# A change to a kernel

A Trainium2 kernel in Tile. Each change is traced through the code before it is run; then its result is given, and at the end why.

## The inputs

From the reference program:

~~~python
D_MODEL = 1024
BATCH = 1
SEQ = 512
DEPTH = 1
D_BRANCH = 512
N_BRANCHES = 3
EPS = 1e-6
GMLP_CHUNK = 128
GMLP_GROUPS = 4
GMLP_GDIM = D_BRANCH // GMLP_GROUPS
GLA_HEADS = 4
GLA_DK = D_BRANCH // 2 // GLA_HEADS
GLA_DV = D_BRANCH // GLA_HEADS
GLA_GATE_RANK = 16
GLA_GATE_TAU = 16.0
GLA_CHUNK = 64
DSA_HEADS = 4
DSA_HDIM = D_BRANCH // DSA_HEADS
DSA_IDX_HEADS = 4
DSA_IDX_DIM = 64
DSA_QBLOCK = 128
DSA_TOPK_MAX = 256
N_BUCKETS = 32
MAX_DISTANCE = 128
N_GROUPS = 4
EXPERTS_PER_GROUP = 4
N_EXPERTS = N_GROUPS * EXPERTS_PER_GROUP
D_EXPERT = 256
TOPK_IN_GROUP = 2
IN_SIZES = (
    D_BRANCH, D_BRANCH,
    GLA_HEADS * GLA_DK, GLA_HEADS * GLA_DK,
    GLA_HEADS * GLA_DV, GLA_HEADS * GLA_DV,
    GLA_GATE_RANK,
    DSA_HEADS * DSA_HDIM, DSA_HEADS * DSA_HDIM, DSA_HEADS * DSA_HDIM,
    DSA_IDX_HEADS * DSA_IDX_DIM, DSA_IDX_DIM, DSA_IDX_HEADS,
    N_BRANCHES * D_MODEL,
)
N_IN = sum(IN_SIZES)
kernel_name = "hybrid_gmlp_gla_dsa_hier_moe"
~~~

The reference program's inputs, by name, type and shape:

~~~text
x: float32 [1, 512, 1024]
c: float32 [1, 1024]
w_mod: float32 [1, 1024, 6144]
b_mod: float32 [1, 6144]
g_norm1: float32 [1, 1024]
g_norm2: float32 [1, 1024]
w_in: float32 [1, 1024, 7508]
gmlp_ln_g: float32 [1, 512]
gmlp_ln_b: float32 [1, 512]
gmlp_w_s: float32 [1, 4, 128, 128]
gmlp_b_s: float32 [1, 4, 128]
gla_w_gate2: float32 [1, 16, 256]
gla_b_gate: float32 [1, 256]
gla_norm_g: float32 [1, 128]
dsa_qnorm_g: float32 [1, 128]
dsa_knorm_g: float32 [1, 128]
rel_bias: float32 [32, 4]
w_branch: float32 [1, 3, 512, 1024]
b_branch_gate: float32 [1, 3, 1024]
w_out: float32 [1, 1024, 1024]
w_group: float32 [1, 1024, 4]
b_group: float32 [1, 4]
w_router: float32 [1, 1024, 16]
b_router: float32 [1, 16]
w_exp_gate: float32 [1, 16, 1024, 256]
w_exp_up: float32 [1, 16, 1024, 256]
w_exp_down: float32 [1, 16, 256, 1024]
~~~

## The kernel

This version passes the check below. Parts that the changes do not touch are left out, as marked.

~~~python
import math
from contextlib import ExitStack
from types import SimpleNamespace
import numpy as np
import concourse.bass as bass
import concourse.tile as tile
from concourse import mybir
from concourse.bass import ds
from concourse._compat import with_exitstack
FT = mybir.dt.float32
FR = mybir.dt.float32r
I32 = mybir.dt.int32
AF = mybir.ActivationFunctionType
OP = mybir.AluOpType
AX = mybir.AxisListType
PSUM = bass.MemoryType.PSUM
DRAM = bass.MemoryType.DRAM
S = 512
D = 1024
NT = 4
EPS = 1e-6
TOPK = 128
NEG = -1e30
OFF = -3e38
TILES_T = (["sp", "iq0", "iq1"] + [f"gq{i}" for i in range(2)] + [f"gk{i}" for i in range(2)]
           + [f"au{i}" for i in range(4)] + [f"ga{i}" for i in range(24)])
COLS = {"au": 0, "av": 512, "gq": 1024, "gk": 1280, "gv": 1536, "gr": 2048, "lr": 2560, "dq": 2576,
        "dk": 3088, "dv": 3600, "iq": 4112, "ik": 4368, "iw": 4432, "ga": 4436}
TOK = [n + str(i) for n in ("gv", "gr", "av", "dq", "dk", "dv") for i in range(2)]
C_IOTA, C_TOK, C_KC, C_KT, C_KE, C_KO, C_LST = 0, 128, 132, 181, 229, 278, 327
C_END = 455
LV = [1, 2, 4, 8, 16, 32, 64]
def constants():
# ... lines 34 to 39 left out
        same = blk[:, None] == blk[None, :]
# ... lines 41 to 67 left out
    oh = (np.arange(32)[:, None] == bucket[::-1][None, :]).astype(np.float32)
    return np.eye(128, dtype=np.float32), c, neg, oh, tl
def lay_out(a):
    f = {k: np.ascontiguousarray(v) for k, v in a.items()}
# ... lines 72 to 98 left out
    o["w_mod"] = f["w_mod"][0]
    o["b_mod"] = f["b_mod"]
    o["g_norm2"] = f["g_norm2"]
    o["lnv"] = np.concatenate([f["gmlp_ln_g"], f["gmlp_ln_b"], f["gmlp_b_s"].reshape(1, 512)], 1)
    o["gnorm"] = f["gla_norm_g"]
    o["w_s"] = f["gmlp_w_s"][0]
    o["wg2"] = f["gla_w_gate2"][0]
    o["bg2"] = f["gla_b_gate"]
    o["rel"] = f["rel_bias"]
    o["w_branch"] = f["w_branch"][0]
    o["w_out"] = f["w_out"][0]
    o["wr"] = np.concatenate([f["w_group"][0], np.zeros((D, 7), np.float32), f["w_router"][0]], 1)
    o["br"] = np.concatenate([f["b_group"], np.full((1, 7), OFF, np.float32), f["b_router"]], 1)
    o["w_eg"] = f["w_exp_gate"][0]
    o["w_eu"] = f["w_exp_up"][0]
    o["w_ed"] = f["w_exp_down"][0]
    return o
PV_G1, PV_SH, PV_SC, PV_BG, PV_Q, PV_K, PV_C, PV_G2 = 0, 8, 16, 24, 48, 49, 50, 58
def bcast(ap, n, off=0, p=128):
    return bass.AP(tensor=ap.tensor, offset=ap.offset + off, ap=[[0, p], [1, n]])
class Weave:
    def __init__(self):
        self.q, self.t, self.n = [], 0, 0
    def start(self, gen, delay=0):
        self.q.append((self.t + delay, self.n, gen))
        self.n += 1
    def tick(self):
        due = sorted(e for e in self.q if e[0] <= self.t)
        self.q = [e for e in self.q if e[0] > self.t]
        for _, n, g in due:
            d = next(g, None)
            if d is not None:
                self.q.append((self.t + d, n, g))
        self.t += 1
    def drain(self):
        while self.q:
            self.tick()
@with_exitstack
def trunk(ctx: ExitStack, tc: tile.TileContext, I, out, dbg=None):
    nc = tc.nc
    dbg = dbg or {}
    def dump(name, ap):
        if name in dbg:
            nc.sync.dma_start(dbg[name], ap)
    V, A, G, T, SY = nc.vector, nc.scalar, nc.gpsimd, nc.tensor, nc.sync
    consts = ctx.enter_context(tc.tile_pool(name="consts", bufs=1))
    dram = ctx.enter_context(tc.tile_pool(name="dram", bufs=1, space=DRAM))
    pmm = ctx.enter_context(tc.tile_pool(name="pmm", bufs=3, space=PSUM))
    pms = ctx.enter_context(tc.tile_pool(name="pms", bufs=5, space=PSUM))
    sm = ctx.enter_context(tc.tile_pool(name="sm", bufs=2))
    ph1 = ExitStack()
    def pool(name, st=ph1, bufs=1, side="left"):
        return st.enter_context(tc.tile_pool(name=name, bufs=bufs, side=side, reuse_waits="tile"))
    bt_ = pool("bt_", ctx)
    bp = pool("bp")
    sp_ = pool("sp_", bufs=9)
    wps = ExitStack()
    mp = pool("mp", wps)
    ws = pool("ws", wps, bufs=4)
    hps = ExitStack()
    c1 = pool("c1", hps)
    hp = pool("hp", hps, side="right")
    ctx.enter_context(tc.manual_schedule())
    BUFS = {"Y": 2, "YB": 2, "MG": 2, "T1": 1, "T2": 1, "T3": 1, "E": 2}
    def bank(name="ms"):
        return (pmm if name == "mm" else pms).tile([128, 512], FT, name="bank_" + name)
    def sml(name="s"):
        return sp_.tile([128, 512], FT, name=name, tag="s")
    def big(tag, name, dt=FT, n=2048):
        return {"Y": bp, "YB": mp, "T1": mp, "T2": mp}.get(tag, bt_).tile([128, n], dt, name=name, tag=tag, bufs=BUFS[tag])
    def pair(tag, name):
        return [big(tag, name + x, FR).rearrange("p (k t) -> p k t", k=4) for x in "hl"]
    def mm3(o, l, r, first, last):
        for i, (a, b) in enumerate(((0, 0), (0, 1), (1, 0))):
            T.matmul(o, l[a], r[b], start=first and i == 0, stop=last and i == 2)
    def rsqrt(dst, src, scale, n):
        t = sm.tile([128, n], FT, name="rs_t", tag="rs_t", bufs=3)
        V.tensor_scalar(t, src, scale, EPS, OP.mult, OP.add)
        G.tensor_tensor(dst, t, mhalf[:, 0:n], OP.pow)
    def split(hi, lo, src, eng=None, scale=None):
        if scale is None:
            A.activation(hi, src, AF.Copy)
            (eng or V).tensor_tensor(lo, src, hi.bitcast(FT), OP.subtract)
        else:
            A.activation(hi, src, AF.Copy, scale=scale)
            V.scalar_tensor_tensor(lo, src, scale, hi.bitcast(FT), OP.mult, OP.subtract)
    ident = consts.tile([128, 128], FT, name="ident")
    pv = consts.tile([128, 66], FT, name="pv")
    A.dma_start(pv, I["pv"])
    A.dma_start(ident, I["id"])
    mhalf = consts.tile([128, 16], FT, name="mhalf")
    ones_c = consts.tile([128, 128], FT, name="ones_c")
    G.memset(mhalf, -0.5)
    G.memset(ones_c, 1.0)
    xt_ = [big("T3", "xa"), big("E", "xb")]
    xts = [xt_[ti // 2][:, (ti % 2) * 1024:(ti % 2) * 1024 + 1024] for ti in range(NT)]
    for ti in range(NT):
        SY.dma_start(xts[ti], I["x"][ti * 128:(ti + 1) * 128])
    wmr, first_raw = [], {}
    def load_mod(dc):
        t = big(("Y", "YB")[dc % 2], "wmod").rearrange("p (k h c) -> p k h c", k=8, h=2)
        a = I["w_mod"]
        for h in range(2):
            SY.dma_start(t[:, :, h, :], bass.AP(tensor=a.tensor, offset=a.offset + dc * 128 + 1024 * h,
                                                ap=[[8 * 6144, 128], [6144, 8], [1, 128]]))
        wmr.append(t)
    def load_unit(src, k):
        raw = ws.tile([128, 1024], FT, name="raw", bufs=3)
        SY.dma_start(raw.rearrange("p (k c) -> p k c", k=k), src)
        return raw
    def split_unit(raw, k, hl=None, eng=None):
        hi, lo = hl or (ws.tile([128, 1024], FR, name="whi"), ws.tile([128, 1024], FR, name="wlo"))
        split(hi, lo, raw, eng)
        return [t.rearrange("p (k c) -> p k c", k=k) for t in (hi, lo)]
    def first_load(i):
        first_raw[i] = load_unit(I["w_t"][i].rearrange("p (k c) -> p k c", k=8), 8)
    mgt = [big("MG", f"mg_{i}", FR) for i in range(2)]
    fu = {}
    def first_split(i):
        hl = None if i < 4 else [mgt[j][:, (i - 4) * 1024:(i - 3) * 1024] for j in range(2)]
        fu[i] = split_unit(first_raw[i], 8, hl, G)
    load_mod(0)
    first_load(0)
    load_mod(1)
    first_load(1)
    th = sm.tile([128, 8], FT, name="c_th")
    A.activation(th, pv[:, PV_C:PV_C + 8], AF.Tanh, scale=0.5)
    c_act = consts.tile([128, 8], FT, name="c_act")
    V.scalar_tensor_tensor(th, th, 1.0, pv[:, PV_C:PV_C + 8], OP.add, OP.mult)
    V.tensor_scalar(c_act, th, 0.5, None, OP.mult)
    bsc = consts.tile([128, 8], FT, name="bsc")
    V.tensor_scalar(bsc, pv[:, PV_SC:PV_SC + 8], 1.0, None, OP.add)
    bgh = consts.tile([128, 24], FT, name="bgh")
    V.tensor_scalar(bgh, pv[:, PV_BG:PV_BG + 24], 0.5, None, OP.mult)
    gqk = consts.tile([128, 1], FT, name="gqk")
    V.tensor_tensor(gqk, pv[:, PV_Q:PV_Q + 1], pv[:, PV_K:PV_K + 1], OP.mult)
    hT = [hp.tile([128, 8, 512], FR, name="hTh"), hp.tile([128, 8, 512], FR, name="hTl")]
    xnT = [big("T1", "xnT0").rearrange("p (k t) -> p k t", k=4), big("T2", "xnT1").rearrange("p (k t) -> p k t", k=4)]
    ss = sm.tile([128, 4], FT, name="ss", bufs=1)
    rstd = sm.tile([128, 4], FT, name="rstd1", bufs=1)
    for ti in range(NT):
        scr = big("E", "scr", n=1024)
        A.activation(scr, xts[ti], AF.Square, accum_out=ss[:, ti:ti + 1])
        rsqrt(rstd[:, ti:ti + 1], ss[:, ti:ti + 1], 1.0 / D, 1)
        V.tensor_scalar(xts[ti], xts[ti], rstd[:, ti:ti + 1], None, OP.mult)
    def x_t(dc):
        b = bank()
        for ti in range(NT):
            T.transpose(b[:, ti * 128:(ti + 1) * 128], xts[ti][:, dc * 128:(dc + 1) * 128], ident)
        def evac():
            if dc % 2 or dc > 3:
                A.activation(xnT[dc // 4][:, dc % 4], b, AF.Copy)
            else:
                V.tensor_copy(xnT[dc // 4][:, dc % 4], b)
        return evac
    mods_ = {}
    def mod_gemv(dc):
# ... lines 256 to 267 left out
    def mod_apply(dc):
        md = mods_.pop(dc)
        mc = sm.tile([128, 2], FT, name="mc", bufs=3)
        V.tensor_scalar(mc[:, 0:1], md[:, 0:1], pv[:, PV_SH + dc:PV_SH + dc + 1], None, OP.add)
        V.tensor_scalar(mc[:, 1:2], md[:, 1:2], bsc[:, dc:dc + 1], pv[:, PV_G1 + dc:PV_G1 + dc + 1], OP.add, OP.mult)
        hf = sml("hf")
        A.activation(hf, xnT[dc // 4][:, dc % 4], AF.Identity, bias=mc[:, 0:1], scale=mc[:, 1:2])
        split(hT[0][:, dc], hT[1][:, dc], hf)
    sb = {}
    def first_mm(i, dc):
        if i not in sb:
            sb[i] = bank("mm" if i < 3 else "ms")
        mm3(sb[i], [x[:, dc] for x in fu[i]], [x[:, dc] for x in hT], dc == 0, dc == 7)
    def first_c(dc):
        n = min(2 * (dc + 1), 6)
        for i in range(n):
            for d in (range(dc + 1) if i >= n - 2 and dc < 3 else (dc,)):
                first_mm(i, d)
    loads = [(load_mod, 2), (first_load, 2), (first_load, 3), (load_mod, 3), (first_load, 4), (first_load, 5), (load_mod, 4),
             (load_mod, 5), (load_mod, 6), (load_mod, 7)]
    for dc in range(9):
        for _ in range((3, 3, 2, 1, 1, 0, 0, 0, 0)[dc]):
# ... lines 290 to 294 left out
        if dc < 8:
            mod_gemv(dc)
        ev = [x_t(i) for i in {1: (3, 4), 2: (5,), 3: (6,), 4: (7,)}.get(dc, ())]
        if dc == 0:
            first_split(0)
# ... lines 300 to 308 left out
    TLr = c1.tile([128, 1280], FR, name="TLr")
    tl0 = big("E", "tl0")
    SY.dma_start(tl0, I["tl"])
    mk = c1.tile([128, 768], mybir.dt.uint8, name="mk")
    masks = [mk[:, 128 * i:128 * (i + 1)] for i in range(6)]
    neg0 = c1.tile([128, 128], FT, name="neg0")
# ... lines 315 to 319 left out
    gnb = c1.tile([128, 128], FT, name="gnb")
    SY.dma_start(gnb, bcast(I["gnorm"], 128))
    t5 = sml("t5")
    relt = sm.tile([32, 4], FT, name="relt", bufs=1)
    SY.dma_start(t5[0:32, :], I["t5"])
    SY.dma_start(relt, I["rel"])
    u_d = dram.tile([4, 640], FT, name="u_d")
    m_d = dram.tile([128, 4, 640], FT, name="m_d")
    mod_d = dram.tile([2, 1024], FT, name="mod_d")
    wv = Weave()
    R = SimpleNamespace()
    sc_t = [None]
    bg = []
    def fill(n):
        for _ in range(min(n, len(bg))):
            bg.pop(0)()
# ... lines 336 to 338 left out
    def add_units(lst):
        i0 = len(units)
        units.extend(lst)
        return list(range(i0, len(units)))
    def prefetch(upto_split, upto_load, maxs=1):
        while pos_["load"] < min(upto_load, len(units)) and pos_["load"] < pos_["split"] + 3:
            u = pos_["load"]
            uraw[u] = load_unit(*units[u][1:3])
            pos_["load"] += 1
        n = 0
        while pos_["split"] < min(upto_split, pos_["load"]) and n < maxs:
            u = pos_["split"]
            kind, src, k = units[u][:3]
# ... lines 352 to 357 left out
    def need(us):
        while us and pos_["split"] <= us[-1]:
            prefetch(us[-1] + 1, us[-1] + 3)
    rounds_per_tick = [1]
    def chunk(us, fn):
        need(us)
        wv.tick()
        fn()
        n, u = 0, us[-1] + 1
        while u < len(units) and n < 2:
            n += units[u][0] == "w"
            u += 1
        prefetch(u, u + 3)
        fill(rounds_per_tick[0])
    def job_t(name, evac):
        us = add_units([("w", I["w_t"][TILES_T.index(name)].rearrange("p (k c) -> p k c", k=8), 8)])
        def run():
            b = bank("mm")
            for hf in range(2):
                def go(hf=hf):
                    g = usplit[us[0]]
                    for kt in range(4 * hf, 4 * hf + 4):
                        mm3(b, [x[:, kt] for x in g], [x[:, kt] for x in hT], kt == 0, kt == 7)
                chunk(us, go)
            evac(b)
        jobs.append(run)
    def job_m(name, evac):
        i = 2 * TOK.index(name)
        us = add_units([("w", I["w_m"][i + q].rearrange("p (k c) -> p k c", k=4), 4) for q in range(2)])
        def run():
            for j in range(2):
                b = bank("mm")
                for t in range(2):
                    def go(t=t):
                        g = [usplit[u] for u in us]
                        ti = 2 * j + t
                        for kt in range(8):
                            mm3(b[:, t * 256:t * 256 + 256], [x[:, kt, ti * 128:(ti + 1) * 128] for x in hT],
                                [x[:, kt % 4] for x in g[kt // 4]], kt == 0, kt == 7)
                    chunk(us, go)
                evac(b.rearrange("p (t c) -> p t c", t=2), j)
        jobs.append(run)
    def job_a(hf, kt, q, fn):
        a = I["w_mod"]
        src = bass.AP(tensor=a.tensor, offset=a.offset + kt * 6144 + 2048 + 2048 * hf + 1024 * q, ap=[[8 * 6144, 128], [1, 1024]])
        add_units([(fn, src.rearrange("p (k c) -> p k c", k=1), 1)])
    def job_f(fn):
        jobs.append(fn)
    def go_all():
        while jobs:
            jobs.pop(0)()
    def indexer():
# ... lines 410 to 423 left out
        V.tensor_copy(gqk_t[:, 1, 0], sb[5])
        yield 1
        wv.start(gate_decay(gaug))
        iwb = bank()
        for ti in range(NT):
            T.transpose(iwb[:, 4 * ti:4 * ti + 4], iwT[32:36, ti * 128:(ti + 1) * 128], ident[32:36, 32:36])
        iw = c1.tile([128, 16], FT, name="iw")
# ... lines 431 to 435 left out
        uz = sm.tile([4, 128], FT, name="uz", bufs=1)
# ... lines 437 to 439 left out
        SY.dma_start(m_d, bass.AP(tensor=u_d.tensor, offset=u_d.offset, ap=[[0, 128], [640, 4], [1, 640]]))
        yield 2
        lst = []
        for ti in (1, 2, 3):
            wd = 128 * (ti + 1)
            sc = c1.tile([128, wd], FT, name=f"sc{ti}")
            sc_t.append(sc)
            for h in range(4):
# ... lines 448 to 458 left out
                if h % 2:
                    yield 1
            dg = sc[:, ti * 128:(ti + 1) * 128]
            G.affine_select(dg, dg, [[-1, 128]], OP.is_ge, -1e38, base=0, channel_multiplier=1)
            def rnd(sc=sc, r=0):
                m8 = sm.tile([128, 8], FT, name="m8", bufs=4)
                V.max(m8, sc)
                V.match_replace(sc, m8, sc, -3e38)
                if r == TOPK // 8 - 1:
                    V.tensor_scalar(sc, sc, -3e38, NEG, OP.not_equal, OP.mult)
            for r in range(TOPK // 8):
                lst.append((r, ti, rnd))
        for r, _, f in sorted(lst, key=lambda a: (a[0], a[1])):
            bg.append(lambda f=f, r=r: f(r=r))
    gqk_t = big("T1", "gqkT").rearrange("p (a h t) -> p a h t", a=2, h=2)
    st = {}
    def gate_decay(gaug):
        ghl = big("E", "ghl", FR).rearrange("p (a t c) -> p a t c", a=2, t=4)
        st["ghl"] = ghl
        ms = []
# ... lines 479 to 494 left out
        dump("ghl", ghl.bitcast(FT))
        yield None
    def gla():
        ghl, gv, sg, yb = st["ghl"], st["gv"], st["sg"], st["yb"]
# ... lines 499 to 512 left out
        def scale_qk(E, lv, half):
            B = (LV + [128, 256])[lv]
            e5 = E.rearrange("p (n u b) -> p n u b", u=2, b=B)
            for u in range(2):
                src = gqk_t[:, 1 - u, half].rearrange("p (n u b) -> p n u b", u=2, b=B)
                (V if u else G).tensor_tensor(e5[:, :, u, :], e5[:, :, u, :], src[:, :, u, :], OP.mult)
        def decay(E, grp, hc, ti):
            b = bank()
            parts = [(0, 512, grp * 512)]
            if grp and ti % 2:
                parts = [(0, 384, 512), (384, 128, 1024)]
            for o, n, c0 in parts:
                for k in range(2):
                    T.matmul(b[:, o:o + n], ghl[:, k, ti, hc], TLr[:, c0:c0 + n], start=k == 0, stop=k == 1)
            A.activation(E[:, :, ti * 128:(ti + 1) * 128], b.rearrange("p (l t) -> p l t", l=4), AF.Exp)
        def finish(half, AD, AO1, AO2):
            yts = []
            for q in range(2):
# ... lines 531 to 541 left out
                oss = sm.tile([128, 4], FT, name="oss")
# ... lines 543 to 546 left out
                ors = sm.tile([128, 4], FT, name="ors")
# ... lines 548 to 553 left out
                yts.append(yt)
                yield 1
            yield 1
            for q in range(2):
                b = bank()
                for ti in range(NT):
                    T.transpose(b[:, ti * 128:(ti + 1) * 128], yts[q][:, ti * 128:(ti + 1) * 128], ident)
                split(yb[0][:, 2 * half + q], yb[1][:, 2 * half + q], b)
                yield 1
        for half in range(2):
            hc = slice(half * 128, half * 128 + 128)
            AD = [c1.tile([128, 512], FT, name=f"AD{q}") for q in range(2)]
            AO1 = [c1.tile([128, 512], FT, name=f"AO1{q}") for q in range(2)]
            AO2 = [c1.tile([128, 256], FT, name=f"AO2{q}") for q in range(2)]
            for q in range(2):
                G.memset(AD[q], 0.0)
            for grp in range(2):
                E = big("E", "E").rearrange("p (l t) -> p l t", l=4)
                for ti in range(2):
                    decay(E, grp, hc, ti)
                yield 1
                for ti in range(2, 4):
                    decay(E, grp, hc, ti)
                if grp == 0:
                    for q in range(2):
                        pairs(AD, q, 0, gqk_t[:, 1, half], gqk_t[:, 0, half], 0)
                yield 1
                scale_qk(E[:, 0], 4 * grp, half)
                scale_qk(E[:, 1], 4 * grp + 1, half)
                yield 1
                for l in range(4):
                    lv = 4 * grp + l
                    if l + 2 < 4:
                        scale_qk(E[:, l + 2], lv + 2, half)
                    for q in range(2):
                        if lv < 7:
                            pairs(AD, q, 0, E[:, l], E[:, l], lv + 1 if lv < 5 else LV[lv])
                        else:
# ... lines 592 to 596 left out
                            A.activation(AO2[q], b[:, 0:256], AF.Copy)
                    yield 1
            E2 = sml("E2")
            b = bank()
# ... lines 601 to 608 left out
            scale_qk(E2, 8, half)
            yield 1
            for q in range(2):
                hb = 64 * q
# ... lines 613 to 616 left out
                A.activation(AO1[q], b, AF.Copy)
            yield 1
            yield from finish(half, AD, AO1, AO2)
        dump("ybh", yb[0].bitcast(FT))
        dump("ybl", yb[1].bitcast(FT))
        st["gla_done"] = True
    def gmlp_ln():
        av = st["av"]
# ... lines 625 to 632 left out
        A.activation(av, av, AF.Gelu_apprx_tanh)
        yield 1
        G.affine_select(w4, w4, [[0, 4], [-1, 128]], OP.is_ge, 0.0, base=0, channel_multiplier=1)
        for ti in range(NT):
            bs = sm.tile([128, 6], FT, name="bst")
            mv = sm.tile([128, 2], FT, name="bmv")
            V.bn_stats(bs, av[:, ti])
            V.bn_aggr(mv, bs)
            rv = sm.tile([128, 1], FT, name="lrs")
# ... lines 642 to 644 left out
            G.tensor_tensor(av[:, ti], av[:, ti], lnv[1], OP.add)
            yield 1
        b = bank()
        for g in range(4):
            T.transpose(b[:, g * 128:(g + 1) * 128], wsr[:, g * 128:(g + 1) * 128], ident)
        A.activation(wsT, b, AF.Copy)
    def gmlp_mix():
        av, au, wsT, lnv, ya = st["av"], st["au"], st["wsT"], st["lnv"], st["ya"]
        A.activation(au, au, AF.Gelu_apprx_tanh)
        yield 1
        for g in range(4):
            b = bank()
# ... lines 657 to 662 left out
            G.tensor_tensor(t, t, au[:, g], OP.mult)
            yield 1
            split(ya[0][:, g], ya[1][:, g], t)
        dump("yah", ya[0].bitcast(FT))
        dump("yal", ya[1].bitcast(FT))
    wv.start(indexer())
    def ev_gk1(b):
        V.tensor_copy(gqk_t[:, 1, 1], b)
        dump("gqk", gqk_t)
    job_t("gk1", ev_gk1)
    def f():
        st["av"] = big("YB", "av").rearrange("p (t c) -> p t c", t=4)
        st["au"] = big("YB", "au").rearrange("p (t c) -> p t c", t=4)
        st["ya"] = pair("Y", "ya")
    job_f(f)
    for i in range(2):
        def ev(b, j, i=i):
            A.activation(st["av"][:, 2 * j:2 * j + 2, i * 256:(i + 1) * 256], b, AF.Copy)
        job_m(f"av{i}", ev)
    job_f(lambda: wv.start(gmlp_ln()))
    for g in range(4):
        def ev(b, g=g):
            A.activation(st["au"][:, g], b, AF.Copy)
        job_t(f"au{g}", ev)
    job_f(lambda: wv.start(gmlp_mix()))
    def f():
        st["gv"] = big("T2", "gv").rearrange("p (t c) -> p t c", t=4)
        st["sg"] = big("T3", "sg").rearrange("p (t c) -> p t c", t=4)
        st["yb"] = pair("YB", "yb")
        V.tensor_scalar(gnb, gnb, 0.5, None, OP.mult)
    for i in range(2):
        def ev(b, j, i=i):
            A.activation(st["gv"][:, 2 * j:2 * j + 2, i * 256:(i + 1) * 256], b, AF.Copy)
        if i == 0:
            job_f(f)
        job_m(f"gv{i}", ev)
    job_f(lambda: wv.start(gla(), 1))
    for i in range(2):
        def ev(b, j, i=i):
            t = sml("gth").rearrange("p (t c) -> p t c", t=2)
            A.activation(t, b, AF.Tanh, scale=0.5)
            V.scalar_tensor_tensor(t, t, 1.0, b, OP.add, OP.mult)
            for q in range(2):
                G.tensor_tensor(st["sg"][:, 2 * j:2 * j + 2, i * 256 + q * 128:i * 256 + q * 128 + 128],
                                t[:, :, q * 128:(q + 1) * 128], gnb[:, None, :].to_broadcast([128, 2, 128]), OP.mult)
        job_m(f"gr{i}", ev)
    def job_up(n, i):
        us = add_units([("w", I["w_branch"][n].rearrange("(k p) d -> p k d", p=128)[:, :, i * 256:i * 256 + 256], 4)])
        def run():
            y = st["y" + "abc"[n]]
            for q in range(2):
                dt = 2 * i + q
                b = bank("mm")
                def go():
                    g = usplit[us[0]]
                    c = slice(q * 128, q * 128 + 128)
                    for k in range(4):
                        mm3(b, [x[:, k, c] for x in g], [x[:, k] for x in y], k == 0, k == 3)
                chunk(us, go)
                m = st["mg"][dt // 4][:, dt % 4]
                t = st["gate", n, dt]
                if n == 0:
                    V.scalar_tensor_tensor(m, t, 1.0, b, OP.add, OP.mult)
                else:
                    u = sml("ut")
                    V.scalar_tensor_tensor(u, t, 1.0, b, OP.add, OP.mult)
                    if n == 1:
                        G.tensor_tensor(m, m, u, OP.add)
                    else:
                        V.tensor_tensor(u, m, u, OP.add)
                        split(st["mgs"][0][dt // 4][:, dt % 4], st["mgs"][1][dt // 4][:, dt % 4], u, scale=0.5)
        jobs.append(run)
    def branch(n):
        for i in range(4):
            for q in range(2):
                dt = 2 * i + q
                def ev(b, dt=dt):
                    t = sml("gate")
                    A.activation(t, b, AF.Tanh, scale=0.5, bias=bgh[:, 8 * n + dt:8 * n + dt + 1])
                    st["gate", n, dt] = t
                job_t(f"ga{8 * n + dt}", ev)
            job_up(n, i)
    def f():
        st["mg"] = [big("MG", "mg").rearrange("p (k t) -> p k t", k=4) for _ in range(2)]
    job_f(f)
    branch(0)
    def f():
        while not st.get("gla_done"):
            wv.tick()
        st["qT"] = big("T1", "qT").rearrange("p (h t) -> p h t", h=4)
        st["kT"] = big("T2", "kT").rearrange("p (h t) -> p h t", h=4)
        st["dv"] = big("T3", "dv").rearrange("p (t c) -> p t c", t=4)
    job_f(f)
    def qk_norm(qr, nm, i, j):
        dst = st["qT" if nm == "dq" else "kT"]
        sq = sml("sq")
        qr4 = qr.rearrange("p (a c) -> p a c", a=4)
        G.tensor_tensor(sq, qr, qr, OP.mult)
        s4 = sm.tile([128, 4], FT, name="qss")
        r4 = sm.tile([128, 4], FT, name="qrs")
        yield 1
        V.tensor_reduce(s4, sq.rearrange("p (a c) -> p a c", a=4), AX.X, OP.add)
        rsqrt(r4, s4, 1.0 / 128, 4)
        V.tensor_tensor(qr4, qr4, r4[:, :, None].to_broadcast([128, 4, 128]), OP.mult)
        yield 1
        pt = bank()
        for a in range(4):
            T.transpose(pt[:, a * 128:(a + 1) * 128], qr4[:, a], ident)
        o = dst[:, 2 * i:2 * i + 2, 256 * j:256 * j + 256].rearrange("p h (t x) -> p t h x", t=2)
        pi = pt.rearrange("p (t h x) -> p t h x", t=2, h=2)
        if nm == "dq":
            A.activation(o, pi, AF.Copy, scale=gqk)
        else:
            A.activation(o, pi, AF.Copy)
    def mod_unit(hf, kt, q):
        def fn(raw):
            if (kt, q) == (0, 0):
                st["acc", hf] = big("E", "acc")
            acc = st["acc", hf]
            c = slice(1024 * q, 1024 * q + 1024)
            if kt == 0:
                V.tensor_scalar(acc[:, c], raw, c_act[:, 0:1], None, OP.mult)
            else:
                V.scalar_tensor_tensor(acc[:, c], raw, c_act[:, kt:kt + 1], acc[:, c], OP.mult, OP.add)
        return fn
    def mod_rows(hf):
        acc = st["acc", hf]
        o = st["mod", hf] = big("T3" if hf else "E", "modb")
        for j in range(4):
            s = slice(j * 512, (j + 1) * 512)
            bm = sml("bm")
            A.dma_start(bm, bcast(I["b_mod"], 512, off=2048 * (hf + 1) + j * 512))
            g2 = None
            if hf and j < 2:
                g2 = sml("g2")
                A.dma_start(g2, bcast(I["g_norm2"], 512, off=512 * j))
            b = bank()
            T.matmul(b, ones_c, acc[:, s], start=True, stop=True)
            yield 1
            if g2 is None:
                V.tensor_tensor(o[:, s], b, bm, OP.add)
            else:
                V.tensor_tensor(bm, b, bm, OP.add)
                V.scalar_tensor_tensor(o[:, s], bm, 1.0, g2, OP.add, OP.mult)
            if hf == (j < 2):
                A.dma_start(mod_d[1 - hf:2 - hf, 512 * (j % 2):512 * (j % 2) + 512], (o if g2 is None else bm)[0:1, s if g2 is None else slice(0, 512)])
            yield 1
    def router_consts():
        lst = sml("lst")[:, 0:128]
        A.dma_start(lst, I["cst"][:, C_LST:C_END])
        A.dma_start(R.mcol, mod_d.rearrange("a (k p) -> p a k", p=128))
        yield 5
        V.tensor_copy(R.ones, ones_c)
        V.tensor_copy(R.lst, lst)
        V.tensor_copy(R.tok, R.cst[:, C_TOK:C_TOK + 4, None].to_broadcast([128, 4, 4]))
        V.scalar_tensor_tensor(R.mcol[:, 0], R.mcol[:, 0], 1.0, pv[:, PV_G2:PV_G2 + 8], OP.add, OP.mult)
        t = sml("shw")[:, 0:216].rearrange("p (k n) -> p k n", k=8)
        V.tensor_tensor(t, R.wrs, R.mcol[:, 1, :, None].to_broadcast([128, 8, 27]), OP.mult)
        V.tensor_tensor(R.wrs, R.wrs, R.mcol[:, 0, :, None].to_broadcast([128, 8, 27]), OP.mult)
        t2 = sml("shr")
        V.tensor_reduce(t2[:, 0:27], t.rearrange("p k n -> p n k"), AX.X, OP.add)
        b = bank()
        T.matmul(b[:, 0:27], ones_c, t2[:, 0:27], start=True, stop=True)
        yield 1
        V.tensor_tensor(R.brb, R.brb, b[:, 0:27], OP.add)
    mods = [(hf, kt, q) for hf in (1, 0) for kt in range(8) for q in range(2)]
    def some_mods(n):
        for _ in range(min(n, len(mods))):
            m = mods.pop(0)
            job_a(*m, mod_unit(*m))
    for nm in ("dq", "dk"):
        for i in range(2):
            def ev(b, j, i=i, nm=nm):
                qr = sml("qr")
                A.activation(qr, b.rearrange("p t c -> p (t c)"), AF.Copy)
                wv.start(qk_norm(qr, nm, i, j), 1)
            job_m(f"{nm}{i}", ev)
            some_mods(3)
    for i in range(2):
        def ev(b, j, i=i):
            A.activation(st["dv"][:, 2 * j:2 * j + 2, i * 256:(i + 1) * 256], b, AF.Copy)
        job_m(f"dv{i}", ev)
        some_mods(3)
    def attend(h, ti):
        wd = 128 * (ti + 1)
        qT, kT, dv = st["qT"], st["kT"], st["dv"]
        if ti == 0:
            bt = sml("bt")
            SY.dma_start(bt, bass.AP(tensor=m_d.tensor, offset=m_d.offset + h * 640 + 127, ap=[[4 * 640 - 1, 128], [1, 512]]))
            st["bt", h] = bt
            st["yc_b", h] = bank()
            yield 1
        bt = st["bt", h]
        b = bank()
        T.matmul(b[:, 0:wd], qT[:, h, ti * 128:(ti + 1) * 128], kT[:, h, 0:wd], start=True, stop=True)
        L = sml("L")
        V.scalar_tensor_tensor(L[:, 0:wd], b[:, 0:wd], 128 ** -0.5, bt[:, 384 - 128 * ti:512], OP.mult, OP.add)
        mx, nm, z, rz = [sm.tile([128, 1], FT, name=n, bufs=3) for n in ("mx", "nmx", "z", "rz")]
        ng = neg0 if ti == 0 else sc_t[ti]
        V.tensor_tensor_reduce(L[:, 0:wd], L[:, 0:wd], ng, 1.0, -3e38, OP.add, OP.max, mx)
        V.tensor_scalar(nm, mx, -1.0, None, OP.mult)
        A.activation(L[:, 0:wd], L[:, 0:wd], AF.Exp, bias=nm, accum_out=z)
        V.reciprocal(rz, z)
        V.tensor_scalar(L[:, 0:wd], L[:, 0:wd], rz, None, OP.mult)
        yield 2
        pt = bank()
        for si in range(ti + 1):
            T.transpose(pt[:, si * 128:(si + 1) * 128], L[:, si * 128:(si + 1) * 128], ident)
        pT = sml("pT")
        A.activation(pT[:, 0:wd], pt[:, 0:wd], AF.Copy)
        yield 1
        yb_ = st["yc_b", h]
        for si in range(ti + 1):
            T.matmul(yb_[:, ti * 128:(ti + 1) * 128], dv[:, si, h * 128:(h + 1) * 128],
                     pT[:, si * 128:(si + 1) * 128], start=si == 0, stop=si == ti)
        if ti == 3:
            yc = st["yc"]
            split(yc[0][:, h], yc[1][:, h], yb_)
            if h == 3:
                st["att_done"] = True
                dump("ych", yc[0].bitcast(FT))
                dump("ycl", yc[1].bitcast(FT))
    def f():
        fill(len(bg))
        st["yc"] = pair("Y", "yc")
        n = 0
        for h in range(4):
            for ti in range(NT):
                wv.start(attend(h, ti), n + (2 if ti == 0 else 3))
                n += 1
    job_f(f)
    for i in range(4):
        for q in range(2):
            dt = 2 * i + q
            def ev(b, dt=dt):
                t = sml("gate")
                A.activation(t, b, AF.Tanh, scale=0.5, bias=bgh[:, 8 + dt:8 + dt + 1])
                st["gate", 1, dt] = t
            job_t(f"ga{8 + dt}", ev)
            some_mods(1)
        job_up(1, i)
        some_mods(1)
    RAWS = ["E"] + ["X"] * 4 + ["MG", "MG", "Y", "Y"]
    order = list(range(16)) + ["x"]
    raws = {}
    ex_v = []
    def expert_src(e, i):
        nm, k = (("w_eg", 8), ("w_eu", 8), ("w_ed", 2))[i]
        src = I[nm][e] if isinstance(e, int) else I[nm][ds(e, 1)].rearrange("e k f -> (e k) f")
        return src.rearrange("(p k) f -> p (k f)", k=k)
    def load_raw(j):
        if j >= 51:
            return
        e = order[j // 3]
        if e == "x":
            if not ex_v:
                ex_v.append(nc.sync.value_load(R.ex_i[0:1, 0:1], min_val=0, max_val=15))
            e = ex_v[0]
        n = len(RAWS)
        if j < n:
            raws[j] = R.rawx.tile([128, 2048], FT, name="raw_x") if RAWS[j] == "X" else big(RAWS[j], "raw_e")
        else:
            raws[j] = raws[j - n]
        SY.dma_start(raws[j], expert_src(e, j % 3))
    def load_x():
        st["x1"] = [big("Y", "x1").rearrange("p (t c) -> p t c", t=2) for _ in range(2)]
        for j in range(2):
            SY.dma_start(st["x1"][j], I["x"][256 * j:256 * j + 256].rearrange("(t p) d -> p t d", p=128))
    def f():
        while not st.get("att_done"):
            wv.tick()
        st["mgs"] = [[big(t, "mgs", FR).rearrange("p (k t) -> p k t", k=4) for t in r] for r in (("T1", "T2"), ("YB", "YB"))]
        wv.start(mod_rows(1), 1)
        wv.start(mod_rows(0), 9)
    some_mods(99)
    job_f(f)
    branch(2)
    def f():
        for i in range(2):
            dump(f"mg{i}", st["mg"][i])
        hps.close()
        rp = pool("rp", ctx, side="right")
        R.sm2 = pool("sm2", ctx, 2, side="right")
        for n, shp, dt in (("cst", [C_LST], FT), ("wrs", [8, 27], FT), ("brb", [27], FT), ("ex_i", [1], I32), ("ssp", [4, 4], FT),
                           ("rs2", [4], FT), ("LG", [4, 27], FT), ("EL", [4, 22], FT), ("MT", [2, 4, 8], FT), ("comb", [4, 16], FT),
                           ("mem", [4, 16], FR), ("ones", [128], FR), ("lst", [128], FR), ("tok", [4, 4], FR), ("e16", [4, 16], FT), ("e4", [4, 4], FT), ("z", [2, 4], FT), ("nmem", [4, 16], FT), ("mcol", [2, 8], FT), ("pos", [4, 16], FT),
                           ("tw", [16, 4, 4], FR), ("twx", [4, 4], FR), ("posx", [4], FT), ("key", [49], FT), ("pa", [4, 16], FT),
                           ("cnt", [16], FT), ("nov_i", [1], I32), ("nover", [1], FT)):
            setattr(R, n, rp.tile([128] + shp, dt, name=n))
        G.memset(R.EL, OFF)
        G.memset(R.MT, OFF)
        A.dma_start(R.wrs, I["wr"].rearrange("(k p) n -> p k n", p=128))
        A.dma_start(R.brb, bcast(I["br"], 27))
        A.dma_start(R.cst, I["cst"][:, 0:C_LST])
        wv.start(router_consts(), 1)
        R.rawx = pool("rawx", ctx, bufs=4, side="right")
        load_raw(0)
        load_raw(1)
    jobs.insert(len(jobs) - 1, f)
    h2_d = dram.tile([512, 1024], FT, name="h2_d")
    X1 = lambda t: st["x1"][t // 2][:, t % 2]
    xT, part = {}, [0] * 4
    def out_evac(t, c0, n, b):
        c = slice(c0, c0 + n)
        u = sml("mx1")[:, 0:n]
        V.tensor_tensor(u, b, st["mod", 0][:, c], OP.mult)
        V.tensor_tensor(X1(t)[:, c], X1(t)[:, c], u, OP.add)
        sq = sml("sq2")[:, 0:n]
        A.activation(sq, X1(t)[:, c], AF.Square, scale=1.0 / 32, accum_out=R.ssp[:, t, part[t]:part[t] + 1])
        part[t] += 1
    def x1_t(t, c0, n, eng=None):
        b = bank()
        for i in range(0, n, 128):
            T.transpose(b[:, i:i + 128], X1(t)[:, c0 + i:c0 + i + 128], ident)
        d = sml("x1T")
        if eng is None:
            A.activation(d[:, 0:n], b[:, 0:n], AF.Copy)
        else:
            eng.tensor_copy(d[:, 0:n], b[:, 0:n])
        for i in range(0, n, 128):
            xT[t, (c0 + i) // 128] = d[:, i:i + 128]
    def logits(t, ks, last=7, b=None):
        b = b or bank()
        for k in ks:
            T.matmul(b[:, 0:27], xT.pop((t, k)), R.wrs[:, k], start=k in (0, 4), stop=k in (3, 7))
        if 3 in ks:
            V.tensor_copy(R.LG[:, t], b[:, 0:27])
        elif 7 in ks:
            V.tensor_tensor(R.LG[:, t], R.LG[:, t], b[:, 0:27], OP.add)
        return b
    def norm_pre(t):
        for i in range(1, 3):
            V.tensor_tensor(R.ssp[:, t, 0:1], R.ssp[:, t, 0:1], R.ssp[:, t, i:i + 1], OP.add)
    def norm2(t):
        s = R.sm2.tile([128, 1], FT, name="ms2")
        V.scalar_tensor_tensor(s, R.ssp[:, t, 3:4], EPS, R.ssp[:, t, 0:1], OP.add, OP.add)
        G.tensor_tensor(R.rs2[:, t:t + 1], s, mhalf[:, 0:1], OP.pow)
    def norm_lg(t):
        V.scalar_tensor_tensor(R.LG[:, t], R.LG[:, t], R.rs2[:, t:t + 1], R.brb, OP.mult, OP.add)
    def h2_rows(t, hf, eng=None):
        s = slice(hf * 512, hf * 512 + 512)
        s2 = slice(1024 + hf * 512, 1024 + hf * 512 + 512)
        h2 = sml("h2")
        if eng is None:
            V.scalar_tensor_tensor(h2, X1(t)[:, s], R.rs2[:, t:t + 1], st["mod", 1][:, s], OP.mult, OP.mult)
        else:
            A.activation(h2, X1(t)[:, s], AF.Copy, scale=R.rs2[:, t:t + 1])
            G.tensor_tensor(h2, h2, st["mod", 1][:, s], OP.mult)
        G.tensor_tensor(h2, h2, st["mod", 0][:, s2], OP.add)
        SY.dma_start(h2_d[t * 128:(t + 1) * 128, s], h2)
    def out_rows(t):
        SY.dma_start(out[t * 128:(t + 1) * 128], X1(t))
    def route(t):
        lg, el, m1, m2 = R.LG[:, t], R.EL[:, t], R.MT[:, 0, t], R.MT[:, 1, t]
        V.tensor_reduce(m1[:, 0:1], lg[:, 0:4], AX.X, OP.max)
        r = R.sm2.tile([128, 11], FT, name="rt_g")
        V.match_replace(r, m1, lg[:, 0:11], -OFF)
        ng = R.sm2.tile([128, 4], FT, name="rt_n")
# ... lines 1021 to 1023 left out
        m8 = R.sm2.tile([128, 8], FT, name="rt_8")
        V.max(m8, el[:, 0:16])
        V.tensor_copy(m2[:, 0:2], m8[:, 0:2])
        r2 = R.sm2.tile([128, 22], FT, name="rt_r")
# ... lines 1028 to 1030 left out
    def weights():
        e16, e4, z = R.e16, R.e4, R.z
        V.tensor_tensor(e16, R.EL[:, :, 0:16], R.MT[:, 1, :, 0:1].to_broadcast([128, 4, 16]), OP.subtract)
        V.tensor_tensor(e4, R.LG[:, :, 0:4], R.MT[:, 0, :, 0:1].to_broadcast([128, 4, 4]), OP.subtract)
        A.activation(e16, e16, AF.Exp)
        A.activation(e4, e4, AF.Exp)
        V.tensor_tensor(e16, e16, R.mem.bitcast(FT), OP.mult)
        V.tensor_reduce(z[:, 0], e16, AX.X, OP.add)
        V.tensor_reduce(z[:, 1], e4, AX.X, OP.add)
        V.tensor_tensor(z[:, 0], z[:, 0], z[:, 1], OP.mult)
        V.reciprocal(z[:, 0], z[:, 0])
        V.tensor_tensor(R.comb, e16, z[:, 0, :, None].to_broadcast([128, 4, 16]), OP.mult)
    def tile_chain(t):
        x1_t(t, 512, 512)
        norm_pre(t)
        norm2(t)
        yield 1
        logits(t, range(4, 8))
        norm_lg(t)
        h2_rows(t, 0)
        h2_rows(t, 1)
        out_rows(t)
        route(t)
# ... lines 1054 to 1059 left out
    def out_mm(t, g, kts):
        if (t, g) not in ob:
            ob[t, g] = bank("mm")
        for kt in kts:
            mm3(ob[t, g][:, 0:256], [m[kt // 4][:, kt % 4, t * 128:(t + 1) * 128] for m in st["mgs"]],
                [x[:, kt % 4] for x in usplit[us_o[2 * g + kt // 4]]], kt == 0, kt == 7)
    def half_t(t):
        x1_t(t, 0, 512)
        yield 1
        logits(t, range(4))
    def f():
        load_x()
        k7 = range(7)
        seq = [(t, g) for g in range(2) for t in range(4)] + [(0, 2), (1, 2), (0, 3), (1, 3), (2, 2), (2, 3), (3, 2), (3, 3)]
        for t, g in seq:
            parts = {(0, 0): [(0, k7)], (1, 0): [(1, k7), (0, (7,)), (1, (7,))]}.get((t, g), [(t, range(8))])
            def go():
                for t_, kts in parts:
                    out_mm(t_, g, kts)
            chunk(us_o[:2 * g + 2], go)
            for t_ in {(0, 0): (), (1, 0): (0, 1)}.get((t, g), (t,)):
                if (t_, g) == (3, 3):
                    norm_pre(3)
                out_evac(t_, 256 * g, 256, ob[t_, g][:, 0:256])
            if g == 1:
                wv.start(half_t(t), 1)
            elif g == 3 and t < 3:
                wv.start(tile_chain(t), 1)
            for j in {(3, 1): (2,), (0, 2): (3,), (1, 2): (4,), (0, 3): (5,), (1, 3): (6,), (3, 2): (7,)}.get((t, g), ()):
                load_raw(j)
    job_f(f)
    go_all()
    wv.drain()
    wps.close()
    es = ExitStack()
    gp = pool("gp", es, bufs=3)
    ep = pool("ep", es, bufs=2)
    wfull = {}
    def w_units(e):
# ... lines 1099 to 1101 left out
        def gu_unit(q, i, eng):
            if i == 0:
                gu.append([gp.tile([128, 4, 512], FR, name="gu" + x) for x in "hl"])
            k, c = slice(4 * q, 4 * q + 4), slice(i * 256, i * 256 + 256)
            split(gu[q][0][:, :, c], gu[q][1][:, :, c], r[i][:, k], eng)
        def dn_unit(q, eng):
            dn.append([ep.tile([128, 1024], FR, name=f"dn{x}{q}", bufs=1) for x in "hl"])
            split(dn[q][0], dn[q][1], r[2][:, q], eng)
        nx = lambda i: load_raw(3 * e + i + len(RAWS))
        return [lambda: gu_unit(0, 0, V), lambda: gu_unit(0, 1, G), lambda: (gu_unit(1, 0, V), nx(0)), lambda: (gu_unit(1, 1, G), nx(1)),
                lambda: dn_unit(0, V), lambda: (dn_unit(1, V), nx(2))]
    posT = R.pos.rearrange("p t e -> p e t")
    oh_, X_, wsl_, idx_, XT_, act_, aT_ = {}, {}, {}, {}, {}, {}, {}
    def one_hot(e, po=None):
        if po is None:
            po = R.posx if order[e] == "x" else posT[:, order[e]]
        oh = sp_.tile([128, 512], FR, name="oh", tag="s").rearrange("p (t j) -> p t j", t=4)
        V.tensor_tensor(oh, R.cst[:, None, C_IOTA:C_IOTA + 128].to_broadcast([128, 4, 128]),
                        po[:, :, None].to_broadcast([128, 4, 128]), OP.is_equal)
        oh_[e] = oh
    def slot_rows(e, b=None):
        if b is None:
            b = bank()
            for ti in range(NT):
                T.matmul(b[:, 0:4], oh_[e][:, ti], R.tok[:, ti], start=ti == 0, stop=ti == 3)
        idx = R.sm2.tile([128, 1], I32, name="idx", bufs=6)
        V.tensor_copy(idx, b[:, 0:1])
        X = st["mod", 1][:, 0:1024] if e % 3 == 2 else ep.tile([128, 1024], FT, name="X")
        G.indirect_dma_start(X, None, h2_d, bass.IndirectOffsetOnAxis(idx[:, 0:1], 0))
        X_[e], idx_[e] = X, idx
    def slot_w(e):
        twe = R.twx if order[e] == "x" else R.tw[:, order[e]]
        b, oh = bank(), oh_.pop(e)
        for ti in range(NT):
            T.matmul(b[:, 0:4], oh[:, ti], twe[:, ti], start=ti == 0, stop=ti == 3)
        wsl = R.sm2.tile([128, 2], FT, name="wsl", bufs=6)
        V.tensor_copy(wsl, b[:, 1:3])
        V.tensor_tensor(wsl[:, 0:1], wsl[:, 0:1], wsl[:, 1:2], OP.add)
        wsl_[e] = wsl
        return b
    def slots(e):
        slot_rows(e, slot_w(e))
    def x_rows(e):
        X = X_.pop(e)
        XT = [ep.tile([128, 8, 128], FR, name="XT" + x) for x in "hl"]
        for hf in range(2):
            b = bank()
            for k in range(4):
                T.transpose(b[:, k * 128:(k + 1) * 128], X[:, 4 * hf + k::8], ident)
            s = slice(4 * hf, 4 * hf + 4)
            split(XT[0][:, s], XT[1][:, s], b.rearrange("p (k t) -> p k t", k=4))
        XT_[e] = XT
    gb = {}
    def gate_up(e, kts):
        if e not in gb:
            gb[e] = bank("mm")
        for kt in kts:
            mm3(gb[e], [x[:, kt] for x in XT_[e]], [x[:, kt % 4] for x in wfull[e][0][kt // 4]], kt == 0, kt == 7)
    def activate(e):
        b, act = gb.pop(e), sml("act")
        A.activation(act[:, 0:256], b[:, 0:256], AF.Silu)
        V.tensor_tensor(act[:, 0:256], act[:, 0:256], b[:, 256:512], OP.mult)
        act_[e] = act
    def act_t(e):
        b, act = bank(), act_.pop(e)
        for k in range(2):
            T.transpose(b[:, k * 128:(k + 1) * 128], act[:, k:256:2], ident)
        aT = [sp_.tile([128, 512], FR, name="aT", tag="s")[:, 0:256].rearrange("p (k t) -> p k t", k=2) for _ in range(2)]
        split(aT[0], aT[1], b[:, 0:256].rearrange("p (k t) -> p k t", k=2))
        aT_[e] = aT
    def down(e):
        dn, aT = wfull[e][1], aT_.pop(e)
        y = st["mod", 0][:, 1024 * (e % 2):1024 * (e % 2) + 1024]
        for j in range(2):
            b = bank()
            c = slice(j * 512, j * 512 + 512)
            for k in range(2):
                mm3(b, [x[:, k] for x in aT], [x[:, c] for x in dn[k]], k == 0, k == 1)
            V.scalar_tensor_tensor(y[:, c], b, wsl_[e][:, 0:1], st["mod", 1][:, 1024 + 512 * j:1536 + 512 * j], OP.mult, OP.mult)
        G.indirect_dma_start(out, bass.IndirectOffsetOnAxis(idx_[e][:, 0:1], 0), y, None, compute_op=OP.add)
# ... lines 1182 to 1209 left out
    UN = [w_units(0)]
# ... lines 1211 to 1225 left out
    def choose(tiles):
        t = lambda n, k: tiles.tile([128, k], FT, name=n)
# ... lines 1228 to 1240 left out
        m64 = tiles.tile([128, 4, 16], FT, name="km64")
# ... lines 1242 to 1252 left out
    def overflow():
        V.memset(R.key, 1.0)
        V.tensor_tensor(R.key[:, 0:48].rearrange("p (e c) -> p e c", c=3), R.cnt[:, :, None].to_broadcast([128, 16, 3]),
                        R.cst[:, C_KT:C_KT + 48].rearrange("p (e c) -> p e c", c=3), OP.is_gt)
        V.tensor_reduce(R.nover, R.key[:, 0:48], AX.X, OP.add)
        V.tensor_scalar(R.nov_i, R.nover, -1.0, 0.0, OP.add, OP.max)
        V.tensor_tensor(R.key, R.key, R.cst[:, C_KC:C_KC + 49], OP.mult)
        choose(R.sm2)
# ... lines 1261 to 1268 left out
    NE = len(order)
    for e in range(NE + 1):
        none = [lambda: None] * 6
        UN.append(w_units(e + 1) if e + 1 < NE else none)
        U = UN[e + 1][:4] + UN[e][4:]
# ... lines 1274 to 1303 left out
    def expert(rv):
        raw = []
        for i in range(3):
            raw.append(lp.tile([128, 2048], FT, name=f"raw{i}"))
            SY.dma_start(raw[i], expert_src(rv, i))
        oh = lp.tile([128, 4, 128], FR, name="oh")
# ... lines 1310 to 1314 left out
        idx = lp.tile([128, 1], I32, name="idx")
        V.tensor_copy(idx, b[:, 0:1])
        wsl = lp.tile([128, 2], FT, name="wsl")
        V.tensor_copy(wsl, b[:, 1:3])
        V.tensor_tensor(wsl[:, 0:1], wsl[:, 0:1], wsl[:, 1:2], OP.add)
        X = lp.tile([128, 1024], FT, name="X")
        G.indirect_dma_start(X, None, h2_d, bass.IndirectOffsetOnAxis(idx[:, 0:1], 0))
        gu = [lp.tile([128, 8, 512], FR, name="gu" + x) for x in "hl"]
        dn = [lp.tile([128, 2, 1024], FR, name="dn" + x) for x in "hl"]
        XT = [lp.tile([128, 8, 128], FR, name="XT" + x) for x in "hl"]
# ... lines 1325 to 1337 left out
        act = lp.tile([128, 256], FT, name="act")
# ... lines 1339 to 1343 left out
        aT = [lp.tile([128, 2, 128], FR, name="aT" + x) for x in "hl"]
        split(aT[0], aT[1], b[:, 0:256].rearrange("p (k t) -> p k t", k=2))
        y = lp.tile([128, 1024], FT, name="y")
# ... lines 1347 to 1357 left out
def kernel(**inputs):
    import concourse.bacc as _bacc
    from concourse.bass_utils import run_bass_kernel_spmd as _run
    arrays = {f"in_{k}_dram": v for k, v in lay_out({k: np.asarray(v) for k, v in inputs.items()}).items()}
    nc = _bacc.Bacc("TRN2", target_bir_lowering=False, num_devices=1)
    I = {k[3:-5]: nc.dram_tensor(k, v.shape, mybir.dt.from_np(v.dtype), kind="ExternalInput").ap() for k, v in arrays.items()}
    out = nc.dram_tensor("out_0_dram", (S, D), FT, kind="ExternalOutput").ap()
    with tile.TileContext(nc) as tc:
        trunk(tc, I, out)
    r = _run(nc, [arrays], core_ids=[0])
    return r.results[0]["out_0_dram"].reshape(1, S, D)
~~~

## The check

Each version is built for the chip and then run in the instruction-level simulator with its race detector on. The run must end, and the outputs must be finite and agree with the reference within bounds. A version can fail by a data race, a semaphore race, a deadlock, NaN or inf, wrong values, a read of memory that it has not written, or a refusal by the build. The simulator fills memory that was never written with NaN and refuses most reads of bytes that still belong to an earlier tile. Tile gives a tile its slot at its first write; tiles of one tag take their slots in the order in which the code first writes them, while other ready work may be reordered; a deadlock over slots is found when the kernel is built.

## Change 1, to the kernel above

~~~diff
--- before.py
+++ after.py
@@ -165,7 +165,7 @@
     def sml(name="s"):
         return sp_.tile([128, 512], FT, name=name, tag="s")
     def big(tag, name, dt=FT, n=2048):
-        return {"Y": bp, "YB": mp, "T1": mp, "T2": mp}.get(tag, bt_).tile([128, n], dt, name=name, tag=tag, bufs=BUFS[tag])
+        return {"Y": mp, "YB": mp, "T1": bp, "T2": bp}.get(tag, bt_).tile([128, n], dt, name=name, tag=tag, bufs=BUFS[tag])
     def pair(tag, name):
         return [big(tag, name + x, FR).rearrange("p (k t) -> p k t", k=4) for x in "hl"]
     def mm3(o, l, r, first, last):
@@ -747,11 +747,8 @@
     job_f(f)
     branch(0)
     def f():
-        while not st.get("gla_done"):
-            wv.tick()
-        st["qT"] = big("T1", "qT").rearrange("p (h t) -> p h t", h=4)
-        st["kT"] = big("T2", "kT").rearrange("p (h t) -> p h t", h=4)
-        st["dv"] = big("T3", "dv").rearrange("p (t c) -> p t c", t=4)
+        st["qT"] = big("Y", "qT").rearrange("p (h t) -> p h t", h=4)
+        st["kT"] = big("Y", "kT").rearrange("p (h t) -> p h t", h=4)
     job_f(f)
     def qk_norm(qr, nm, i, j):
         dst = st["qT" if nm == "dq" else "kT"]
@@ -764,7 +761,7 @@
         V.tensor_reduce(s4, sq.rearrange("p (a c) -> p a c", a=4), AX.X, OP.add)
         rsqrt(r4, s4, 1.0 / 128, 4)
         V.tensor_tensor(qr4, qr4, r4[:, :, None].to_broadcast([128, 4, 128]), OP.mult)
-        yield 1
+        yield 2
         pt = bank()
         for a in range(4):
             T.transpose(pt[:, a * 128:(a + 1) * 128], qr4[:, a], ident)
@@ -821,6 +818,7 @@
         V.tensor_tensor(R.wrs, R.wrs, R.mcol[:, 0, :, None].to_broadcast([128, 8, 27]), OP.mult)
         t2 = sml("shr")
         V.tensor_reduce(t2[:, 0:27], t.rearrange("p k n -> p n k"), AX.X, OP.add)
+        yield 1
         b = bank()
         T.matmul(b[:, 0:27], ones_c, t2[:, 0:27], start=True, stop=True)
         yield 1
@@ -837,12 +835,19 @@
                 A.activation(qr, b.rearrange("p t c -> p (t c)"), AF.Copy)
                 wv.start(qk_norm(qr, nm, i, j), 1)
             job_m(f"{nm}{i}", ev)
-            some_mods(3)
+            if (nm, i) == ("dk", 0):
+                def f():
+                    while not st.get("gla_done"):
+                        wv.tick()
+                    st["dv"] = big("T3", "dv").rearrange("p (t c) -> p t c", t=4)
+                job_f(f)
+            if (nm, i) == ("dk", 1):
+                some_mods(4)
     for i in range(2):
         def ev(b, j, i=i):
             A.activation(st["dv"][:, 2 * j:2 * j + 2, i * 256:(i + 1) * 256], b, AF.Copy)
         job_m(f"dv{i}", ev)
-        some_mods(3)
+        some_mods(4)
     def attend(h, ti):
         wd = 128 * (ti + 1)
         qT, kT, dv = st["qT"], st["kT"], st["dv"]
@@ -884,7 +889,7 @@
                 dump("ycl", yc[1].bitcast(FT))
     def f():
         fill(len(bg))
-        st["yc"] = pair("Y", "yc")
+        st["yc"] = [big(t, "yc", FR).rearrange("p (k t) -> p k t", k=4) for t in ("T1", "T2")]
         n = 0
         for h in range(4):
             for ti in range(NT):
@@ -899,10 +904,10 @@
                 A.activation(t, b, AF.Tanh, scale=0.5, bias=bgh[:, 8 + dt:8 + dt + 1])
                 st["gate", 1, dt] = t
             job_t(f"ga{8 + dt}", ev)
-            some_mods(1)
+            some_mods(2)
         job_up(1, i)
         some_mods(1)
-    RAWS = ["E"] + ["X"] * 4 + ["MG", "MG", "Y", "Y"]
+    RAWS = ["E"] + ["X"] * 4 + ["MG", "MG", "T1", "T2"]
     order = list(range(16)) + ["x"]
     raws = {}
     ex_v = []
@@ -925,13 +930,13 @@
             raws[j] = raws[j - n]
         SY.dma_start(raws[j], expert_src(e, j % 3))
     def load_x():
-        st["x1"] = [big("Y", "x1").rearrange("p (t c) -> p t c", t=2) for _ in range(2)]
+        st["x1"] = [big(t, "x1").rearrange("p (t c) -> p t c", t=2) for t in ("T1", "T2")]
         for j in range(2):
             SY.dma_start(st["x1"][j], I["x"][256 * j:256 * j + 256].rearrange("(t p) d -> p t d", p=128))
     def f():
         while not st.get("att_done"):
             wv.tick()
-        st["mgs"] = [[big(t, "mgs", FR).rearrange("p (k t) -> p k t", k=4) for t in r] for r in (("T1", "T2"), ("YB", "YB"))]
+        st["mgs"] = [[big(t, "mgs", FR).rearrange("p (k t) -> p k t", k=4) for t in r] for r in (("Y", "Y"), ("YB", "YB"))]
         wv.start(mod_rows(1), 1)
         wv.start(mod_rows(0), 9)
     some_mods(99)
~~~

### Trace

1. The diff, hunk by hunk.
 - `big`: tag Y moves from pool `bp` to `mp`; tags T1 and T2 move from `mp` to `bp`.
 - The job after `branch(0)`: the `gla_done` spin goes; qT and kT take tag Y; dv is removed here.
 - `qk_norm`: the second `yield 1` becomes `yield 2`.
 - `router_consts`: one more `yield 1` before the `ones_c` matmul.
 - The dq/dk/dv loops: `some_mods(3)` after dq and dk is gone. A job after dk0 spins on `gla_done` and makes dv (T3). `some_mods(4)` follows dk1, dv0 and dv1.
 - yc moves from Y, Y to T1, T2.
 - `some_mods(2)` follows each ga8 to ga15 job.
 - RAWS entries 7 and 8, and x1, move from Y, Y to T1, T2.
 - mgs hi moves from T1, T2 to Y, Y.

2. Space. One big tile is 2048 × 4 = 8192 bytes per partition. `mp` held YB 2 + T1 1 + T2 1 = 32 KiB and now holds YB 2 + Y 2 = 32 KiB. `bp` held Y 2 = 16 KiB and now holds T1 + T2 = 16 KiB. Pool sizes and stack order are the same, so the layout does not grow.

3. Pool lifetime. `wps.close()` frees `mp` after `go_all()` and `wv.drain()`. Is anything of tag Y touched later? The last Y tiles are the hi mgs, read by `out_mm` inside the final job, which `go_all` runs. The raw tiles 7 and 8, which the expert loop refills through `raws[j] = raws[j - n]`, now sit in `bp`, opened on `ph1`, just as the old Y tiles did. No printed line uses Y after the close.

4. Tag Y in order: wmod for dc 0, 2, 4, 6, then ya hi, ya lo, qT, kT, mgs, mgs, with two slots. qT is first written in a `qk_norm` of dq0. ya is last read by `job_up(0, 3)`, the end of `branch(0)`, ahead of dq0 in code. mgs is created only after `while not st.get("att_done")`. att_done is set by attend(3, 3). The start delays are n + 2 (with one extra yield) or n + 3, so the sixteen attends end in order of n and n = 15 is last. All qT and kT reads precede the mgs writes.

5. Tags T1 and T2, one slot each: xnT, then gqkT / gv, then yc, x1, raw 7 / raw 8. yc is made in the job after dv1. gqkT and gv are read by gla, and the spin `while not st.get("gla_done")` sits after dk0, earlier than that job. x1 is loaded by `load_x()` at the head of the last job, while yc is last read by `job_up(2, 3)`, the job before it; tracked releases hold the DMA until those matmuls end.

6. Raw 7 takes T1 from x1[0]. `load_raw(7)` comes after chunk (3, 2). Are the reads of token tiles 0 and 1 issued by then? tile_chain(0) starts after (0, 3). With t advanced inside `tick`, a start of delay 1 leaves one tick empty, so its first step falls in the tick of (2, 2) and its second in (2, 3). tile_chain(1), started after (1, 3), steps in (2, 3) and (3, 2). The second step holds `h2_rows` and `out_rows`. Chunk (3, 2) ticks before `load_raw(7)`, so the last read of x1[0] is already in code. The margin is zero ticks, yet it is the order the old Y slots had too, and x1[0] → raw 7 pairs the same two tiles. Raw 8 replaces x1[1]; its `load_raw(8)` call is on a left-out line, and the diff moves it no earlier.

7. gla now runs beside dq0, dq1 and dk0. Does it share a tag that could starve? Tag E has two slots: ghl for nearly all of gla, and its rotating E. A mod unit's `big("E", "acc")` in that span would need a third. The first `some_mods` units lie after dk1's two weight units. In a dk0 chunk, `u` walks from the end of dk0's units until two "w" units are counted, which are dk1's two, and stops; `prefetch(u, u + 3)` splits only below u. The early load goes to `raw`, not E. The first chunk that can run a mod fn belongs to dk1, after the job that spins on `gla_done`. Closed. Part of `prefetch` is left out, but the printed bound `pos_["split"] < min(upto_split, ...)` decides.

8. dv in T3 follows sg. sg is read by `finish`; dv is made after the spin and written by dv0's evac, later still. The order is kept. `def f()` in the loop is passed as an object to `job_f`, so later redefinitions do not matter.

9. The tag "s", nine slots, with `qk_norm` now overlapping gla. An evac after tick t calls start with delay 1: sq at t + 2, reduce at t + 3, transposes at t + 5. Evacs come every two ticks. At tick t + 5 the qr tiles from t, t + 2 and t + 4 are live, so three, plus at most one or two sq: five. All gates have been consumed by `job_up(0, 3)`. gla adds E2 before `finish`, and in `finish` two yts plus scratch on partly left-out lines (531–553). Printed tiles give about seven, and one or two of scratch still fits nine. The unseen scratch cannot be counted.

10. PSUM banks. `qk_norm` takes pt after the yield and evacuates it in the same step; gla's printed banks are evacuated within their step. dq and dk use "mm" banks, a separate pool. Five "ms" banks suffice on the printed lines. Tanh, Exp and Copy on ScalarE touch no new operand kind; qT and kT are FT in SBUF as before.

11. Does attend see complete qT and kT? The last dk1 evac starts its `qk_norm` at most five ticks before its final step; dv0 and dv1 run eight chunks in between. So every write precedes the attends in code.

12. Mods count: 3 × 4 = 12, then 8 × 2 + 4 × 1 = 20, sum 32 of 32; `some_mods(99)` adds none. The final unit lies before ga16's units, and `need(us)` runs before `wv.tick()` in ga16's first chunk, so acc for hf 0 is finished before `mod_rows(0)`, which starts at delay 9. acc hf 1 and hf 0 fill the two E slots; modb takes acc 1's slot after `mod_rows(1)` has read it (eight ticks), as before.

13. `router_consts`: from f at time T, its steps fall at T + 1, T + 6, T + 7 and T + 8. half_t(0) starts after chunk (0, 1), whose tick is T + 6, so it steps at T + 8 and calls `logits` at T + 9. R.wrs is scaled at T + 6, in time. R.brb is finished at T + 8, and `norm_lg` first runs in tile_chain(0), many ticks on. t2 holds one "s" slot a tick longer, when few are live.

14. Weighing. No printed line gives a fault. The riskiest new access is gla running alongside dq and dk, with E and "s" shared. E closes on the prefetch bound with mods placed after dk1; "s" closes on a count of about seven to nine, with some of `finish` unseen. The residual risk is a slot deadlock there. The forecast is that the version passes.

Verdict before the run: it passes the check (chance of passing: 86 in 100).

### Result

The version passed the check.

## Why change 1 passed

A near version deadlocked:

~~~text
DeadlockException: Deadlock detected!
Tile raw_2704 (needed by I-2705, InstDMACopy from kernel.py::207) is waiting for a slot of tag 'raw' (without tag= or offset=, a tile's tag is its name) of pool 'ws' (bufs=3); all of that tag's slots are held by raw_2496, raw_2559, raw_2616.
Tile acc_2660 (needed by I-2661, InstTensorScalarPtr from kernel.py::781) is waiting for a slot of tag 'E' of pool 'bt_' (bufs=2); all of that tag's slots are held by E_2536, ghl_678.
If the tiles on a line above must be live at the same time, raise bufs= for their tag or give some of them another tag.
  line 1368, in kernel: with tile.TileContext(nc) as tc:
~~~

From that version to this one:

~~~diff
--- before.py
+++ after.py
@@ -836,15 +836,17 @@
                 wv.start(qk_norm(qr, nm, i, j), 1)
             job_m(f"{nm}{i}", ev)
-            some_mods(3)
-    def f():
-        while not st.get("gla_done"):
-            wv.tick()
-        st["dv"] = big("T3", "dv").rearrange("p (t c) -> p t c", t=4)
-    job_f(f)
+            if (nm, i) == ("dk", 0):
+                def f():
+                    while not st.get("gla_done"):
+                        wv.tick()
+                    st["dv"] = big("T3", "dv").rearrange("p (t c) -> p t c", t=4)
+                job_f(f)
+            if (nm, i) == ("dk", 1):
+                some_mods(4)
     for i in range(2):
         def ev(b, j, i=i):
             A.activation(st["dv"][:, 2 * j:2 * j + 2, i * 256:(i + 1) * 256], b, AF.Copy)
         job_m(f"dv{i}", ev)
-        some_mods(3)
+        some_mods(4)
     def attend(h, ti):
         wd = 128 * (ti + 1)
@@ -903,5 +905,5 @@
                 st["gate", 1, dt] = t
             job_t(f"ga{8 + dt}", ev)
-            some_mods(1)
+            some_mods(2)
         job_up(1, i)
         some_mods(1)
~~~

The change lets gla run beside the dq0, dq1 and dk0 projections, because the `gla_done` spin moved later. Until gla has read its last `E` tile, tag E (two slots) has no slot to spare: `ghl` lives past that point and the working `E` rotates in the other slot. A mod unit's `st["acc", hf] = big("E", "acc")` issued in that span needs a third slot.

The near version shows this. Its message has `acc_2660` waiting on E, held by `E_2536` and `ghl_678`, while a `raw` tile waits on `raw_2496`, `raw_2559`, `raw_2616`. There `some_mods(3)` followed dq and dk, so mod units were queued among the weight units and were prefetched while part of gla was still to be issued. Likely the stalled mod unit kept its raw tile, which blocked later weight loads, while its `acc` write held up gla's later VectorE work on `E`, written behind it under `tc.manual_schedule()`; the message does not print that last link.

The passing version queues no mods until `if (nm, i) == ("dk", 1): some_mods(4)`, and puts the spin job after dk0. The walk in `chunk` that sets `u` for `prefetch(u, u + 3)` passes at most two "w" units, so a dk0 chunk splits nothing past dk1's two units; it may load a mod's raw tile, but it runs no mod. The first chunk that can run a mod belongs to dk1, after the spin job, by which point all of gla has been issued.

On a chip. No chip run of this version is shown, and a pass in the simulator leaves that open.

The trace in hindsight. The forecast was right, and step 7 decided it: E's two slots, the two-"w" bound in `chunk`, and the spin ahead of dk1. The near version's message confirms that exact hazard. Step 9's "about seven" for tag "s" and step 10's bank count rested on left-out lines of `finish` and gla; the pass settles that doubt for this build. Step 6 left raw 8's `load_raw(8)` on an unseen line. Step 12's 12 + 16 + 4 = 32 recounts correctly against `mods`, 2 × 8 × 2.

To carry over. When a wait for a long-running generator is moved later in a Tile kernel, list the pool tags it holds and check that no work queued or prefetched before the new wait first writes a tile of a full tag.
